# A change to a kernel

A Trainium2 kernel in raw Bass. Each change is traced through the code before it is run; then its result is given, and at the end why.

## The inputs

From the reference program:

~~~python
D_MODEL = 1024
BATCH = 1
SEQ = 512
DEPTH = 4
CHUNK = 64
N_META = 16
N_MIXERS = 3
N_POOL_LAYERS = (DEPTH + 2) // 3
N_DIFF_LAYERS = (DEPTH + 1) // 3
N_CONV_LAYERS = DEPTH // 3
POOL_WINDOWS = (2, 4, 8, 16)
POOL_GROUP = D_MODEL // len(POOL_WINDOWS)
DA_HEADS = 8
DA_HEAD_DIM = D_MODEL // (2 * DA_HEADS)
Q_BLOCK = 128
REL_BUCKETS = 32
REL_MAX_DIST = 128
CONV_WIDTH = 31
FFN_HIDDEN = ((8 * D_MODEL + 3 * 256 - 1) // (3 * 256)) * 256
RMS_EPS = 1e-6
LN_EPS = 1e-5
SUBLN_EPS = 1e-5
kernel_name = 'hybrid_pool_diffattn_conformer_trunk'
_drawn_inputs = setup_inputs
def setup_inputs(seed: int = 0) -> dict:
    key = jax.random.key(seed)
    ks = jax.random.split(key, 32)
    D, F = D_MODEL, FFN_HIDDEN
    return {
        'x': _normal(ks[0], (BATCH, SEQ, D), 1.0),
        'meta_tokens': _normal(ks[1], (N_META, D), 1.0),
        'norm_mix_g': 1.0 + _normal(ks[2], (DEPTH, D), 0.05),
        'norm_ffn_g': 1.0 + _normal(ks[3], (DEPTH, D), 0.05),
        'final_norm_g': 1.0 + _normal(ks[4], (D,), 0.05),
        'rel_bias_table': _normal(ks[5], (REL_BUCKETS, DA_HEADS), 0.5),
        'pool_w': _normal(ks[6], (N_POOL_LAYERS, len(POOL_WINDOWS), POOL_GROUP, POOL_GROUP), POOL_GROUP ** -0.5),
        'pool_b': _normal(ks[7], (N_POOL_LAYERS, D), 0.02),
        'pool_scale': 0.5 + _normal(ks[8], (N_POOL_LAYERS, D), 0.05),
        'attn_w_qkv': _normal(ks[9], (N_DIFF_LAYERS, D, 3 * D), D ** -0.5),
        'attn_w_o': _normal(ks[10], (N_DIFF_LAYERS, D, D), D ** -0.5),
        'attn_lambda_q1': _normal(ks[11], (N_DIFF_LAYERS, DA_HEAD_DIM), 0.1),
        'attn_lambda_k1': _normal(ks[12], (N_DIFF_LAYERS, DA_HEAD_DIM), 0.1),
        'attn_lambda_q2': _normal(ks[13], (N_DIFF_LAYERS, DA_HEAD_DIM), 0.1),
        'attn_lambda_k2': _normal(ks[14], (N_DIFF_LAYERS, DA_HEAD_DIM), 0.1),
        'attn_subln_g': 1.0 + _normal(ks[15], (N_DIFF_LAYERS, 2 * DA_HEAD_DIM), 0.05),
        'conv_w_in': _normal(ks[16], (N_CONV_LAYERS, D, 2 * D), D ** -0.5),
        'conv_b_in': _normal(ks[17], (N_CONV_LAYERS, 2 * D), 0.02),
        'conv_dw_w': _normal(ks[18], (N_CONV_LAYERS, CONV_WIDTH, D), CONV_WIDTH ** -0.5),
        'conv_dw_b': _normal(ks[19], (N_CONV_LAYERS, D), 0.02),
        'conv_ln_g': 1.0 + _normal(ks[20], (N_CONV_LAYERS, D), 0.05),
        'conv_ln_b': _normal(ks[21], (N_CONV_LAYERS, D), 0.02),
        'conv_w_out': _normal(ks[22], (N_CONV_LAYERS, D, D), D ** -0.5),
        'conv_b_out': _normal(ks[23], (N_CONV_LAYERS, D), 0.02),
        'ffn_w_gate': _normal(ks[24], (DEPTH, D, F), D ** -0.5),
        'ffn_w_up': _normal(ks[25], (DEPTH, D, F), D ** -0.5),
        'ffn_w_down': _normal(ks[26], (DEPTH, F, D), F ** -0.5),
    }
def setup_inputs(seed=0):
    import zlib
    import numpy as np
    out = dict(_drawn_inputs(seed))
    spreads = {}
    factors = {'conv_b_in': 6.062, 'conv_dw_b': 3.624, 'conv_ln_b': 6.416, 'conv_b_out': 4.35}
    for name, (base, spread) in spreads.items():
        noise = np.random.default_rng([zlib.crc32(name.encode()), seed]).standard_normal(out[name].shape)
        drawn = base * np.exp(spread * noise) if base else spread * noise
        out[name] = __import__('jax').numpy.asarray(drawn.astype(out[name].dtype))
    for name, factor in factors.items():
        out[name] = (out[name] * factor).astype(out[name].dtype)
    return out
~~~

## The kernel

This version passes the check below. Parts that the changes do not touch are left out, as marked.

~~~python
import math
from contextlib import ExitStack
import numpy as np
import concourse.bass as bass
from concourse import mybir
F32 = mybir.dt.float32
F32R = mybir.dt.float32r
I32 = mybir.dt.int32
ALU = mybir.AluOpType
ACT = mybir.ActivationFunctionType
ds = bass.ds
P = 128
D = 1024
SEQ = 512
META = 16
TOK = META + SEQ
HALF = TOK // 2
NB = D // P
PAIRS = NB // 2
NF = 2816 // P
HEADS = 8
# ... lines 22 to 30 left out
QT = SEQ // P
RMS_EPS, LN_EPS, SUBLN_EPS = 1e-6, 1e-5, 1e-5
LAM_INIT = 0.8 - 0.6 * math.exp(-0.3 * 1)
SLOT = 1024
SLOTS = 4
# ... lines 36 to 41 stand in the diff
REL_PITCH = 656
BIAS0 = META + 3 * P
(ROW_MIX, ROW_FFN, ROW_POOL_B, ROW_POOL_S, ROW_CONV_IN, ROW_DW, ROW_DWB, ROW_LNG, ROW_LNB,
 ROW_CONV_OUT, ROW_SUBLN) = 0, 4, 8, 10, 12, 14, 45, 46, 47, 48, 49
ROWS = 64
(R_POOL0, R_FFN0, R_ATTN, R_FFN1, R_CONV, R_LN, R_FFN2, R_POOL3, R_FFN3, R_FINAL) = range(10)
SUMS_BY_TENSOR = (R_POOL0, R_LN)
(H_IN, H_POOL0, H_FFN0, H_ATTN, H_FFN1, H_CONV, H_FFN2, H_POOL3, H_FFN3) = range(9)
# ... lines 50 to 57 left out
    runs = []
# ... lines 59 to 91 left out
class Memory:
    def __init__(self, nc, ctx):
# ... lines 94 to 97 left out
        new = Placer(nc, base, end)
# ... lines 99 to 105 left out
        self.ident = new("ident", [P, P])
# ... lines 107 to 111 left out
        self.tok_x = new("tok_x", [P, 8])
        self.tok_r = new("tok_r", [P, 8])
        self.tok_t = new("tok_t", [P, 8])
        self.tok_i = new("tok_i", [P, 8], I32)
        self.neg_lam = new("neg_lam", [P, 1])
# ... lines 117 to 120 left out
        new = Placer(nc, keep, end)
# ... lines 122 to 134 left out
        new = Placer(nc, keep, end)
# ... lines 136 to 141 left out
        new = Placer(nc, keep, end)
        self.bias = new("bias", [P, HEADS * TOK])
# ... lines 144 to 153 left out
        self.wt_hi = new("wt_hi", [P, 10 * P], F32R)
        self.wt_lo = new("wt_lo", [P, 10 * P], F32R)
        self.wtm_hi = new("wtm_hi", [META, 5, P], F32R)
        self.wtm_lo = new("wtm_lo", [META, 5, P], F32R)
        self.scores = new("scores", [P, 2, TOK])
        self.weights0 = new("weights0", [P, TOK])
        self.weights1 = new("weights1", [P, TOK])
        self.weights_meta = new("weights_meta", [P, P])
        self.o_rows = new("o_rows", [P, 5, P])
        self.o_sq = new("o_sq", [P, 5, P])
# ... lines 164 to 172 stand in the diff
        new = Placer(nc, keep, end)
        self.cv_a = new("cv_a", [P, TOK])
        self.cv_gate = new("cv_gate", [P, TOK])
        self.cv_sig = new("cv_sig", [P, TOK])
        self.cv_u = new("cv_u", [P, UPAD + TOK])
# ... lines 178 to 189 left out
        new = Placer(nc, conv_at, new.offset)
        self.tap_hi = new("tap_hi", [P, 2, TENSOR_TAPS, P], F32R)
        self.tap_lo = new("tap_lo", [P, 2, TENSOR_TAPS, P], F32R)
        new = Placer(nc, y_at, end)
        self.out_rows = new("out_rows", [P, QT, D])
        self.gain_rows = new("gain_rows", [P, D])
class Semaphores:
    def __init__(self, sem):
# ... lines 198 to 234 left out
        self.qkv_read = sem("qkv_read")
# ... lines 236 to 238 left out
        self.scores_read = sem("scores_read")
        self.exps_ready = sem("exps_ready")
        self.weights_ready = sem("weights_ready")
        self.turned = sem("turned")
        self.turned_hi = sem("turned_hi")
        self.turned_lo = sem("turned_lo")
# ... lines 245 to 251 stand in the diff
        self.vec_hi_ready = sem("vec_hi_ready")
        self.vec_lo_ready = sem("vec_lo_ready")
        self.u_ready = sem("u_ready")
        self.u_hi_ready = sem("u_hi_ready")
        self.u_lo_ready = sem("u_lo_ready")
# ... lines 257 to 267 left out
        self.out_ready = sem("out_ready")
def wait(eng, sem, value):
    if not (isinstance(value, int) and value <= 0):
        eng.wait_ge(sem, value)
def pool_sums(r):
# ... lines 273 to 282 stand in the diff
    cols, first = plan()
    tiles = len(cols)
    ctx = ExitStack()
    with ctx:
        m = Memory(nc, ctx)
        s = Semaphores(lambda name: ctx.enter_context(nc.semaphore(name)))
        raw_in = [ctx.enter_context(nc.semaphore(f"raw_in{i}")) for i in range(SLOTS)]
        ps = ctx.enter_context(nc.psum_tensor("ps", [P, 8, 512], F32))
        rel_dram = nc.dram_tensor("rel_scratch", [HEADS, P, REL_PITCH], F32, kind="Internal").ap()
# ... lines 292 to 301 left out
        def _(sp):
# ... lines 303 to 334 left out
            def load_out(name, w, split, per_round):
                t0 = first[name]
                per = per_round * len(split)
                with sp.Fori(0, NB // per_round) as i:
                    for c in range(per):
                        k0, n = sum(split[:c % len(split)]), split[c % len(split)]
# ... lines 341 to 347 left out
            for n, name in enumerate(("attn_lambda_q1", "attn_lambda_k1", "attn_lambda_q2", "attn_lambda_k2")):
                sp.dma_start(m.lam_rows[:, n, :], a[name].to_broadcast([P, HEAD_DIM])).then_inc(s.lam_in, 16)
# ... lines 350 to 376 left out
            sp.wait_ge(s.out_done, 16 * QT)
        @block.gpsimd
        def _(pool):
# ... lines 380 to 386 left out
            pool.drain()
            pool.affine_select(out=m.ident[:, :], in_=m.ident[:, :], compare_op=ALU.not_equal, fill=1.0, base=0,
                               pattern=[[-1, P]], channel_multiplier=1).then_inc(s.consts_ready, 1)
            def sum_squares(r, hn):
                wait(pool, s.token_sums, r)
                wait(pool, s.rstd_sums, r)
                pool.memset(m.sumsq[:, :], 0.0)
                with pool.Fori(0, NB) as d:
# ... lines 395 to 397 left out
                    pool.drain()
                    pool.tensor_tensor(m.sumsq[:, :], m.sumsq[:, :], m.square[:, :], ALU.add)\
                        .then_inc(s.sumsq_ready, 1)
                    pool.drain()
            pool.wait_ge(s.table_in, 16)
            pool.memset(m.rel[:, REL_N:], 0.0)
            for i0, n, b in bucket_runs():
                last = pool.tensor_copy(m.rel[:, i0:i0 + n], m.table[:, b:b + 1].to_broadcast([HEADS, n]))
            pool.drain().then_inc(s.rel_ready, 1)
            sum_squares(R_FFN0, H_POOL0)
            sum_squares(R_ATTN, H_FFN0)
            pool.wait_ge(s.tile_used, first["attn"])
            pool.wait_ge(s.rel_out, 16)
            pool.dma_start(m.bias[:, :].rearrange("p (h n) -> p h n", h=HEADS),
                           bass.AP(rel_dram.tensor, -REL0 - BIAS0, [[REL_PITCH - 1, P], [P * REL_PITCH, HEADS], [1, TOK]]))\
# ... lines 413 to 426 stand in the diff
            pool.drain()
            with pool.Fori(0, NB) as d:
                pool.wait_ge(s.cv_ready, d + 1)
                pool.tensor_tensor(m.cv_sum[:, :], m.cv_sum[:, :], blk(m.cv, d), ALU.add).then_inc(s.cv_summed, 1)
                pool.drain()
# ... lines 432 to 434 left out
            for t in (m.pool_y, m.pool_s0, m.pool_s1):
                last = pool.memset(t[:, :, 0:META], 0.0)
            last.then_inc(s.pool_ready, 1)
# ... lines 438 to 440 left out
        def _(pe):
            def chunk(bank, half, slot, col, x_hi, x_lo, begin, end):
                for w, xs in ((m.w_hi, (x_hi, x_lo)), (m.w_lo, (x_hi,))):
                    for n, x in enumerate(xs):
                        for hf in range(2):
                            mm = pe.matmul(ps[:, bank + hf, 0:half], w[:, slot, col:col + P], x(hf),
# ... lines 447 to 450 left out
            def sum_tokens(r, starts=(0, 128, 256, 384, TOK - P), bank=7):
                pe.wait_ge(s.sumsq_ready, NB * (pool_sums(r) + 1))
                for n, t in enumerate(starts):
                    mm = pe.matmul(ps[:, bank, n:n + 1], m.sumsq[:, t:t + P], m.ones[:, 0:1], start=True, stop=True)
                mm.then_inc(s.token_sums, 1)
            def sum_squares(r, square):
                nth = SUMS_BY_TENSOR.index(r)
                for j in range(PAIRS):
                    pe.wait_ge(s.square_pairs, PAIRS * nth + j + 1)
                    for n, t in enumerate((0, 128, 256, 384, TOK - P)):
                        mm = pe.matmul(ps[:, 7, n * PAIRS + j:n * PAIRS + j + 1], square[:, 2 * j, t:t + P],
                                       m.ones[:, 0:1], start=True, stop=True)
                mm.then_inc(s.token_sums, 1)
            def spread_rstd(r):
                pe.wait_ge(s.diag_ready, r + 1)
                for hf in range(2):
                    mm = pe.matmul(ps[:, 6 + hf, 0:HALF], m.ones[:, :], m.square[:, hf * HALF:(hf + 1) * HALF],
                                   start=True, stop=True)
                mm.then_inc(s.rstd_sums, 1)
            def pool_layer(name, r, hn):
# ... lines 471 to 476 left out
                for g in range(4):
# ... lines 478 to 485 left out
                    for mo in range(2):
                        for k in range(2):
                            mm = chunk(base + 2 * mo, HALF, t % SLOTS, k * 2 * P + mo * P,
                                       operand(m.y_hi, 2 * g + k, 0, HALF), operand(m.y_lo, 2 * g + k, 0, HALF),
                                       k == 0, k == 1)
                    mm.then_inc(s.tile_used, 1)
            def convolve(c, par):
                pe.wait_ge(s.taps_ready, c + 1)
                pe.wait_ge(s.u_lo_ready, c + 1)
                for tap in range(TENSOR_TAPS):
                    for n, (w, u) in enumerate(((m.tap_hi, m.u_hi), (m.tap_hi, m.u_lo), (m.tap_lo, m.u_hi))):
                        for hf in range(2):
                            mm = pe.matmul(ps[:, 4 * par + 2 + hf, 0:HALF], w[:, par, tap, :],
                                           u[:, par, tap + hf * HALF:tap + (hf + 1) * HALF],
                                           start=tap == 0 and n == 0, stop=tap == TENSOR_TAPS - 1 and n == 2)
                mm.then_inc(s.conv_done, 1)
            def pair_layer(name, n, e0, r, yn, hn, t0, half, conv=False):
                tile0 = first[name]
                def pairs(i, head):
                    for par in range(2):
# ... lines 506 to 510 left out
                        for c in range(2):
# ... lines 512 to 517 left out
                            for k in range(NB):
                                if head and par == 0 and c == 0:
                                    pe.wait_ge(s.y_ready, NB * yn + k + 1)
                                mm = chunk(base + 2 * c, half, t % SLOTS, k * P, operand(m.y_hi, k, t0, half),
                                           operand(m.y_lo, k, t0, half), k == 0, k == NB - 1)
                            mm.then_inc(s.tile_used, 1)
# ... lines 524 to 536 left out
            def out_layer(name, hn, x_hi, x_lo, split, per_round, ready, ready0, entry, t0=0, half=HALF):
                tile0 = first[name]
                per = per_round * len(split)
                def round_of(i, head):
                    for g in range(per_round):
                        base = 4 * (g % 2)
                        if head and g < 2:
                            pe.wait_ge(*entry[g])
                        else:
                            pe.wait_ge(s.h_ready, i * per_round + (NB * hn + g - 1))
                        k = 0
                        for c, n in enumerate(split):
                            t = tile0 + g * len(split) + c
                            pe.wait_ge(s.lo_ready, i * per + (t + 1))
                            for kk in range(n):
                                if head and g == 0:
                                    pe.wait_ge(ready, ready0 + k + 1)
                                mm = chunk(base, half, t % SLOTS, kk * P, operand(x_hi, k, t0, half),
                                           operand(x_lo, k, t0, half), k == 0, k == sum(split) - 1)
                                k += 1
                            mm.then_inc(s.tile_used, 1)
                round_of(0, True)
                with pe.Fori(1, NB // per_round) as i:
                    round_of(i, False)
# ... lines 561 to 565 left out
            def project(h, c, k0, k1):
                head = isinstance(h, int) and h == 0
                tile0 = first["attn"]
                if k0 == 0:
                    if head and c == 0:
                        pe.wait_ge(s.h_ready, NB * H_FFN0 + 7)
                    elif c == 2:
                        pe.wait_ge(s.qkv_read, h * 3 + 1)
                    elif not head:
                        pe.wait_ge(s.qkv_read, h * 3)
                for k in range(k0, k1):
                    t = tile0 + (c if c < 2 else 2 + k // 4)
                    kk = k if c < 2 else k % 4
                    if kk == 0:
                        pe.wait_ge(s.lo_ready, h * 4 + (t + 1))
                    if head and c == 0:
                        pe.wait_ge(s.y_ready, NB * 1 + k + 1)
                    mm = chunk((0, 2, 0)[c], HALF, t % SLOTS, kk * P, operand(m.y_hi, k, 0, HALF),
                               operand(m.y_lo, k, 0, HALF), k == 0, k == NB - 1)
                    if kk == (7 if c < 2 else 3):
                        mm.then_inc(s.tile_used, 1)
            def score(h, j):
                wait(pe, s.scores_read, h * 5 + j)
                q0 = META + j * P if j < QT else 0
# ... lines 590 to 607 stand in the diff
                    if j < QT:
                        for i in range(j + 1):
                            at = slice(wt_at(j) + i * P, wt_at(j) + (i + 1) * P)
                            parts.append((m.wt_hi[:, at], m.wt_lo[:, at], i + 1, P))
                    o = ps[:, 4, j * P:(j + 1) * P] if j < QT else ps[:, 5, 0:P]
                    for n, (hi, lo, vi, rows) in enumerate(parts):
                        for x, (w, v) in enumerate(((hi, m.v_hi), (lo, m.v_hi), (hi, m.v_lo))):
                            mm = pe.matmul(o, w, v[0:rows, vi, :], start=n == 0 and x == 0,
                                           stop=n == len(parts) - 1 and x == 2)
                mm.then_inc(s.pv_done, 1)
            def turn_rows(rows, meta):
                for i, tile in enumerate(rows):
                    pe.transpose(ps[:, 7, i * P:(i + 1) * P], tile, m.ident[:, :])
                pe.transpose(ps[:, 6, 0:P], meta, m.ident[:, :]).then_inc(s.turned, 1)
            def banks67_free(h, what):
                wait(pe, s.turned_lo, turn_number(h, what))
            def attention_step(h, proj, mid, old):
                h1, h2 = h - 1, h - 2
                if proj:
# ... lines 627 to 633 stand in the diff
                    project(h, 0, 2, 4)
                if mid:
                    pe.wait_ge(s.qk_ready, h1 * 2 + 2)
                    score(h1, 0)
                if proj:
                    project(h, 0, 4, 6)
                if old:
                    if mid:
                        pe.wait_ge(s.scores_read, h1 * 5 + 1)
                    pe.wait_ge(s.turned_lo, turn_number(h, "w3") + 1)
                    weights_times_v(h2)
                if proj:
# ... lines 646 to 649 left out
                if mid:
                    pe.wait_ge(s.qkv_read, h1 * 3 + 3)
# ... lines 652 to 655 left out
                if mid:
                    if old:
                        pe.wait_ge(s.o_copied, h2 + 1)
                    score(h1, 1)
                if proj:
                    project(h, 1, 2, 4)
                if old:
                    pe.wait_ge(s.o_scaled, h2 + 1)
                    banks67_free(h, "o")
                    turn_rows([m.o_rows[:, i, :] for i in range(QT)], m.o_rows[:, QT, :])
                if proj:
# ... lines 667 to 697 stand in the diff
                mm = pe.transpose(ps[:, 6, d * META:(d + 1) * META], m.meta_rows[:, d * P:(d + 1) * P],
                                  m.ident[0:META, 0:META])
            mm.then_inc(s.rows_turned, 1)
            for d in range(NB):
                wait(pe, s.h_ready, d - 5)
                for i in range(QT):
                    mm = pe.transpose(ps[:, d % 6, i * P:(i + 1) * P], m.x_rows[:, i, d * P:(d + 1) * P],
                                      m.ident[:, :])
                mm.then_inc(s.rows_turned, 1)
            pe.wait_ge(s.vec_in, 16 * 11)
            for d in range(NB):
                mm = pe.transpose(ps[:, 7, d * ROWS:(d + 1) * ROWS], m.vec_rows[:, d * P:(d + 1) * P],
                                  m.ident[0:ROWS, 0:ROWS])
            mm.then_inc(s.rows_turned, 1)
            pe.wait_ge(s.vec_ready, 1)
            pool_layer("pool0", R_POOL0, H_POOL0)
            ffn(0, R_FFN0, 0, H_POOL0)
            attention_step(0, True, False, False)
            attention_step(1, True, True, False)
            with pe.Fori(2, HEADS) as h:
# ... lines 718 to 725 stand in the diff
            for hf in range(2):
                mm = pe.matmul(ps[:, 4 + hf, 0:HALF], m.ones[:, :], m.cv_sum[:, hf * HALF:(hf + 1) * HALF],
                               start=True, stop=True)
            mm.then_inc(s.cv_sums, 1)
            sum_squares(R_LN, m.cv_square)
            spread_rstd(R_LN)
            out_layer("conv_out", H_CONV, m.cv_hi, m.cv_lo, (8,), 4, s.cv_lo_ready, 0,
# ... lines 733 to 737 left out
            for i in range(QT):
                if i == 3:
                    pe.wait_ge(s.rstd_ready, R_FINAL + 1)
                for d in range(NB):
                    col = d * TOK + META + i * P
                    mm = pe.transpose(ps[:, 2 * i + d // 4, (d % 4) * P:(d % 4 + 1) * P], m.h[:, col:col + P],
                                      m.ident[:, :])
                mm.then_inc(s.out_turned, 1)
# ... lines 746 to 756 left out
        def _(act):
            def split_hi(t, i, per, n):
# ... lines 759 to 764 left out
                act.activation(m.w_hi[:, slot, 0:n], m.w_raw[:, slot, 0:n], ACT.Copy).then_inc(s.hi_ready, 1)
# ... lines 766 to 799 left out
            def ffn(layer, hn, yn, row, t0=0, n=TOK):
                f0 = NF * layer
                def pair(f):
# ... lines 803 to 805 left out
                    act.activation(blk(m.hid_hi, f, t0, n), m.hid[:, 0:n], ACT.Copy).then_inc(s.hid_hi_ready, 1)
                rounds(f"up{layer}", NF, 2, NF // 2, pair)
                rounds(f"down{layer}", NB, 4, NB // 2,
                       lambda d: None if row is None else y_hi(d, hn, yn, row, 0, TOK))
            def exponentials(h, j):
                rows = P if j < QT else META
                keys = META + (j + 1) * P if j < QT else META
# ... lines 813 to 827 stand in the diff
                if mid:
                    wait(act, s.scores_done, h1 * 5)
                    for c, (hi, x) in enumerate(((m.q_hi, m.q), (m.k_hi, m.k))):
# ... lines 831 to 845 stand in the diff
                                           accum_out=m.o_ss[:, j:j + 1])
                    e.then_inc(s.o_squares, 1)
                if mid:
                    act.wait_ge(s.turned, turn_number(h, "v") + 1)
                    act.activation(m.v_hi[:, 1:, :], ps[:, 7, :].rearrange("p (j e) -> p j e", j=QT), ACT.Copy)
                    act.activation(m.v_hi[0:META, 0, :], ps[0:META, 6, 0:P], ACT.Copy).then_inc(s.turned_hi, 1)
                if proj:
                    split_hi(t0 + 3, h, 4, 512)
                if mid:
                    exponentials(h1, 1)
                if old:
                    act.wait_ge(s.turned, turn_number(h, "o") + 1)
                    act.activation(blk(m.o_hi, h2, META, SEQ), ps[:, 7, :], ACT.Copy, scale=m.sub_gain[:, 0:1])
                    act.activation(blk(m.o_hi, h2, 0, META), ps[:, 6, 0:META], ACT.Copy, scale=m.sub_gain[:, 0:1])\
                       .then_inc(s.turned_hi, 1)
                if proj:
# ... lines 862 to 875 stand in the diff
            act.wait_ge(s.lam_sums, 1)
            act.activation(m.lam_s[:, 2:4], m.lam_s[:, 0:2], ACT.Exp).then_inc(s.lam_exps, 1)
            pool_layer("pool0", 0, H_POOL0, 0, ROW_FFN + 0, 0, TOK)
            ffn(0, H_FFN0, 1, ROW_MIX + 1)
            attention_step(0, True, False, False)
            attention_step(1, True, True, False)
            with act.Fori(2, HEADS) as h:
                attention_step(h, True, True, True)
            attention_step(HEADS, False, True, True)
            attention_step(HEADS + 1, False, False, True)
            rounds("attn_out", NB, 1, 2, lambda d: y_hi(d, H_ATTN, 2, ROW_FFN + 1, 0, TOK))
            ffn(1, H_FFN1, 3, ROW_MIX + 2)
            def conv_gate(c):
# ... lines 889 to 894 left out
                wait(act, s.conv_done, c - 1)
                act.activation(m.u_hi[:, par, :], m.cv_u[:, :], ACT.Copy).then_inc(s.u_hi_ready, 1)
                for tap in range(TENSOR_TAPS):
                    for dst, w in ((m.tap_hi, m.vec_hi), (m.tap_lo, m.vec_lo)):
                        e = act.activation(dst[:, par, tap, :], m.ident[:, :], ACT.Copy,
                                           scale=w[:, ds(c * ROWS + (ROW_DW + tap), 1)].bitcast(F32))
# ... lines 901 to 903 left out
            act.activation(m.vec_hi[:, :], m.vec[:, :], ACT.Copy).then_inc(s.vec_hi_ready, 1)
# ... lines 905 to 907 left out
            for c in range(NB):
                act.wait_ge(s.cv_scaled, c + 1)
                act.activation(blk(m.cv, c), blk(m.cv, c), ACT.Silu, scale=vec_col(ROW_LNG, c),
                               bias=vec_col(ROW_LNB, c)).then_inc(s.cv_silu_ready, 1)
                act.wait_ge(s.cv_silu_ready, c + 1)
                act.activation(blk(m.cv_hi, c), blk(m.cv, c), ACT.Copy).then_inc(s.cv_hi_ready, 1)
# ... lines 914 to 918 left out
        def _(dve):
            def split_lo(t, i, per, n):
# ... lines 921 to 924 left out
                dve.tensor_tensor(m.w_lo[:, slot, 0:n], m.w_raw[:, slot, 0:n],
                                  m.w_hi[:, slot, 0:n].bitcast(F32), ALU.subtract).then_inc(s.lo_ready, 1)
# ... lines 927 to 931 left out
            def rsqrt(x, r, n):
                t = m.tok_t[:, 0:n]
                dve.drain()
                dve.tensor_scalar(m.tok_i[:, 0:n], x.bitcast(I32), 1, None, ALU.logical_shift_right)
                dve.drain()
                dve.tensor_scalar(r.bitcast(I32), m.tok_i[:, 0:n], -1, RSQRT_SEED, ALU.mult, ALU.add)
                for _ in range(3):
                    dve.drain()
                    dve.scalar_tensor_tensor(out=t, in0=r, scalar=-0.5, in1=r, op0=ALU.mult, op1=ALU.mult)
                    dve.drain()
                    dve.tensor_tensor(t, t, x, ALU.mult)
                    dve.drain()
                    dve.scalar_tensor_tensor(out=r, in0=t, scalar=1.5, in1=r, op0=ALU.add, op1=ALU.mult)
                dve.drain()
            def add_squares(r, j, square):
                dve.wait_ge(s.square_ready, NB * SUMS_BY_TENSOR.index(r) + 2 * j + 2)
                a, b = square[:, 2 * j, :], square[:, 2 * j + 1, :]
                dve.tensor_tensor(a, a, b, ALU.add).then_inc(s.square_pairs, 1)
# ... lines 950 to 988 left out
            def pool_layer(name, which, r, gain, hn, yn, row, t0, n):
                tile0 = first[name]
                def pool_group(g):
# ... lines 992 to 1014 left out
                    dve.tensor_tensor(pooled[:, :, 0:win - 1], src[:, :, short], m.pool_y[:, :, short],
                                      ALU.subtract).then_inc(s.pooled_ready, 1)
# ... lines 1017 to 1020 left out
                def residual(g):
# ... lines 1022 to 1027 left out
                    dve.drain()
# ... lines 1029 to 1041 left out
            def out_rounds(name, per_group, n_rounds, half, t0, bank_bias, yn, row):
                def add(d):
# ... lines 1044 to 1047 left out
                    hd = halves(blk(m.h, d, t0, 2 * half))
# ... lines 1049 to 1058 left out
            def ffn(layer, r, yn, row, t0=0, half=HALF):
                f0, e0, n = NF * layer, NF * layer + (NB if layer >= 2 else 0), 2 * half
                parity = [0]
                def pair(f):
# ... lines 1063 to 1072 left out
                    dve.tensor_tensor(m.hid[:, 0:n], m.silu[:, 0:n], m.up[:, 0:n], ALU.mult).then_inc(s.hid_ready, 1)
                    dve.wait_ge(s.hid_hi_ready, f + (f0 + 1))
                    dve.tensor_tensor(blk(m.hid_lo, f, t0, n), m.hid[:, 0:n], blk(m.hid_hi, f, t0, n).bitcast(F32),
                                      ALU.subtract).then_inc(s.hidden_ready, 1)
                rounds(f"up{layer}", NF, 2, NF // 2, pair, lambda: rstd_of(r, RMS_EPS))
                out_rounds(f"down{layer}", 4, NB // 2, half, t0, None, yn, row)
            def row_maxima(h, j):
                rows = P if j < QT else META
                keys = META + (j + 1) * P if j < QT else META
                col = BIAS0 - META - j * P if j < QT else BIAS0
                dve.drain()
# ... lines 1084 to 1088 left out
                for c in range(2):
                    n = min(keys, 512)
                    dve.tensor_tensor_reduce(out=m.scores[0:rows, c, 0:n], in0=ps[0:rows, 4 + c, 0:n],
                                             in1=m.bias_cur[0:rows, col:col + n], scale=1.0, scalar=LOWEST,
                                             op0=ALU.add, op1=ALU.max, accum_out=m.row_max[0:rows, c:c + 1])
                dve.drain()
# ... lines 1095 to 1101 stand in the diff
                    dve.drain()
                dve.tensor_scalar(m.neg_max[0:rows, :], top[0:rows, :], -1.0, None, ALU.mult)\
                   .then_inc(s.scores_read, 1)
            def combine(h, j):
                rows = P if j < QT else META
# ... lines 1107 to 1132 stand in the diff
                                         in1=halves(m.rstd[:, :]), op0=ALU.mult, op1=ALU.mult)\
                   .then_inc(s.qkv_read, 1)
            def attention_step(h, proj, mid, old):
                h1, h2 = h - 1, h - 2
                t0 = first["attn"]
                if mid:
                    for c, (lo, hi, x) in enumerate(((m.q_lo, m.q_hi, m.q), (m.k_lo, m.k_hi, m.k))):
                        dve.wait_ge(s.qk_hi_ready, h1 * 2 + (c + 1))
# ... lines 1141 to 1147 stand in the diff
                    split_lo(t0 + 2, h, 4, 512)
                if mid:
                    combine(h1, 0)
                if proj:
                    if isinstance(h, int) and h == 0:
                        rstd_of(R_ATTN, RMS_EPS)
                    dve.drain()
# ... lines 1155 to 1165 stand in the diff
                                      m.v_hi[:, 1:, :].bitcast(F32), ALU.subtract)
                    dve.tensor_tensor(m.v_lo[0:META, 0, :], ps[0:META, 6, 0:P], m.v_hi[0:META, 0, :].bitcast(F32),
                                      ALU.subtract).then_inc(s.turned_lo, 1)
                    row_maxima(h1, 1)
                if proj:
                    split_lo(t0 + 3, h, 4, 512)
                if mid:
                    combine(h1, 1)
                if old:
                    dve.wait_ge(s.turned_hi, turn_number(h, "o") + 1)
                    dve.scalar_tensor_tensor(out=blk(m.o_lo, h2, META, SEQ), in0=ps[:, 7, :],
                                             scalar=m.sub_gain[:, 0:1], in1=blk(m.o_hi, h2, META, SEQ).bitcast(F32),
                                             op0=ALU.mult, op1=ALU.subtract)
                    dve.scalar_tensor_tensor(out=blk(m.o_lo, h2, 0, META), in0=ps[:, 6, 0:META],
                                             scalar=m.sub_gain[:, 0:1], in1=blk(m.o_hi, h2, 0, META).bitcast(F32),
                                             op0=ALU.mult, op1=ALU.subtract).then_inc(s.turned_lo, 1)
                if mid:
# ... lines 1183 to 1205 stand in the diff
            dve.tensor_copy(m.h[:, :].rearrange("p (d n) -> p d n", d=NB)[:, :, 0:META],
                            ps[:, 6, 0:NB * META].rearrange("p (d n) -> p d n", d=NB))
            for d in range(NB):
                dve.wait_ge(s.rows_turned, d + 2)
# ... lines 1210 to 1216 left out
            for n in range(2):
                dve.drain()
# ... lines 1219 to 1244 left out
            def conv_block(c):
# ... lines 1246 to 1253 left out
                dve.drain()
                dve.wait_ge(s.sig_ready, c + 1)
                dve.scalar_tensor_tensor(out=m.cv_u[:, UPAD:], in0=m.cv_a[:, :], scalar=vec_col(ROW_CONV_IN, c),
                                         in1=m.cv_sig[:, :], op0=ALU.add, op1=ALU.mult).then_inc(s.u_ready, 1)
                dve.drain()
                sums = (blk(m.cv, c), m.cv_odd[:, :])
                for n, tap in enumerate(range(TENSOR_TAPS, TAPS)):
# ... lines 1261 to 1265 left out
                    else:
                        if n % 2 == 0:
                            dve.drain()
                        dve.scalar_tensor_tensor(out=sums[n % 2], in0=u, scalar=vec_col(ROW_DW + tap, c),
                                                 in1=sums[n % 2], op0=ALU.mult, op1=ALU.add)
                    if n == 3:
                        dve.wait_ge(s.u_hi_ready, c + 1)
                        dve.tensor_tensor(m.u_lo[:, par, :], m.cv_u[:, :], m.u_hi[:, par, :].bitcast(F32),
                                          ALU.subtract).then_inc(s.u_lo_ready, 1)
                    if n == 9 and not (isinstance(c, int) and c == 0):
                        add_products(c - 1, 1 - par)
                dve.drain()
# ... lines 1278 to 1282 left out
            dve.drain()
# ... lines 1284 to 1329 left out
~~~

## The check

Each version is built for the chip and then run in the instruction-level simulator with its race detector on. The run must end, and the outputs must be finite and agree with the reference within bounds. A version can fail by a data race, a semaphore race, a deadlock, NaN or inf, wrong values, a read of memory that it has not written, or a refusal by the build. The simulator fills memory that was never written with NaN and refuses most reads of bytes that still belong to an earlier tile. The race detector takes semaphore waits and drains, with what follows from them, as order. Queue order serves between TensorE's matmuls and transposes, except in the row-tile case below; on another engine it does not order a compute instruction's write after an earlier compute instruction's read, whatever the distance. It also counts as data races, when nothing orders them, two engines on one PSUM bank and 32-partition quadrant, reads included; two matmuls from different row tiles of one tiling mode into one bank and quadrant; and two Pool instructions in which different Q7 cores both read or both write the same 16 partitions, the cores being counted from each operand's start partition. A wait on an engine's compute instruction covers its earlier compute instructions. Most reads of SBUF or PSUM bytes last written under another tensor's name are refused, padding included.

## Change 1, to the kernel above

~~~diff
--- before.py
+++ after.py
@@ -36,6 +36,7 @@
 DOWN_SPLIT = (6, 6, 5, 5)
 MASKED = -1e30
 LOWEST = -3e38
+REST = (HALF, HALF + META)
 RSQRT_SEED = 0x5F3759DF
 REL0 = -(TOK - 1)
 REL_N = P - REL0
@@ -164,9 +165,13 @@
         self.row_max = new("row_max", [P, 2])
         self.row_max1 = new("row_max1", [P, 2])
         self.neg_max = new("neg_max", [P, 2])
-        self.row_sum = new("row_sum", [P, 2])
-        self.row_rcp = new("row_rcp", [P, 2])
-        self.row_scale = new("row_scale", [P, 2])
+        self.row_sum = new("row_sum", [P, 10])
+        self.row_ratio = new("row_ratio", [P, 1])
+        self.row_scale = new("row_scale", [P, 5])
+        self.o_x = new("o_x", [P, 5])
+        self.o_r = new("o_r", [P, 5])
+        self.o_t = new("o_t", [P, 5])
+        self.o_i = new("o_i", [P, 5], I32)
         self.o_ss = new("o_ss", [P, 8])
         self.o_hi = new("o_hi", [P, NB * TOK], F32R)
         self.o_lo = new("o_lo", [P, NB * TOK], F32R)
@@ -245,7 +250,9 @@
         self.pv_done = sem("pv_done")
         self.o_copied = sem("o_copied")
         self.o_squares = sem("o_squares")
+        self.o_guessed = sem("o_guessed")
         self.o_scaled = sem("o_scaled")
+        self.row_scales = sem("row_scales")
         self.square_ready = sem("square_ready")
         self.square_pairs = sem("square_pairs")
         self.sig_ready = sem("sig_ready")
@@ -273,10 +280,10 @@
     return sum(x not in SUMS_BY_TENSOR for x in range(r))
 def turn_number(h, what):
     if isinstance(h, int) and h == 1:
-        return {"v": 0, "w0": 1, "w1": 2, "w2": 3}[what]
+        return {"v": 0, "w01": 1, "w2": 2}[what]
     if isinstance(h, int) and h == HEADS + 1:
-        return 6 * h - 8 + {"w3": 0, "o": 1}[what]
-    return h * 6 + ({"w3": 0, "v": 1, "o": 2, "w0": 3, "w1": 4, "w2": 5}[what] - 8)
+        return 5 * h - 7 + {"w3": 0, "o": 1}[what]
+    return h * 5 + ({"w3": 0, "v": 1, "o": 2, "w01": 3, "w2": 4}[what] - 7)
 def wt_at(j):
     return P * (j * (j + 1) // 2)
 def trunk(nc, a, out):
@@ -413,14 +420,34 @@
                 .then_inc(s.bias_in, 16)
             pool.memset(m.weights_meta[:, :], 0.0)
             pool.memset(m.o_ss[:, :], 1.0)
+            pool.memset(m.row_sum[:, :], 1.0)
             pool.wait_ge(s.bias_in, 16)
             for hd in range(HEADS):
                 pool.memset(m.bias[0:CHUNK, hd * TOK + BIAS0 + CHUNK:(hd + 1) * TOK], MASKED)
             pool.drain()
             pool.tensor_copy(m.bias_cur[:, :], m.bias[:, 0:TOK]).then_inc(s.bias_cur_ready, 1)
+            def scale_rows(hd):
+                x, r, t = m.o_x[:, :], m.o_r[:, :], m.o_t[:, :]
+                pool.wait_ge(s.o_guessed, hd + 1)
+                for step in range(3):
+                    if step > 0:
+                        pool.drain()
+                    pool.tensor_tensor(t, r, r, ALU.mult)
+                    pool.drain()
+                    pool.tensor_tensor(t, t, x, ALU.mult)
+                    pool.drain()
+                    pool.tensor_scalar(t, t, -0.5, 1.5, ALU.mult, ALU.add)
+                    pool.drain()
+                    pool.tensor_tensor(r, t, r, ALU.mult)
+                pool.drain()
+                pool.tensor_tensor(m.o_rows[:, :, :], m.o_rows[:, :, :],
+                                   r.rearrange("p (j o) -> p j o", o=1).to_broadcast([P, 5, P]), ALU.mult)\
+                    .then_inc(s.o_scaled, 1)
             with pool.Fori(1, HEADS) as hd:
                 pool.wait_ge(s.scores_read, hd * 5)
                 pool.tensor_copy(m.bias_cur[:, :], m.bias[:, ds(hd * TOK, TOK)]).then_inc(s.bias_cur_ready, 1)
+                scale_rows(hd - 1)
+            scale_rows(HEADS - 1)
             sum_squares(R_FFN1, H_ATTN)
             sum_squares(R_CONV, H_FFN1)
             pool.memset(m.cv_sum[:, :], 0.0)
@@ -590,18 +617,22 @@
                 keys = META + (j + 1) * P if j < QT else META
                 for c in range(2):
                     rows = slice(c * HEAD_DIM, (c + 1) * HEAD_DIM)
-                    for b, k0, k1 in ((4 + c, 0, min(keys, 512)), (6 + c, 512, keys)):
+                    for b, col, k0, k1 in ((4 + c, 0, 0, min(keys, 512)), (2, REST[c], 512, keys)):
                         if k1 > k0:
                             for n, (q, k) in enumerate(((m.q_hi, m.k_hi), (m.q_lo, m.k_hi), (m.q_hi, m.k_lo))):
-                                mm = pe.matmul(ps[:, b, 0:k1 - k0], q[rows, q0:q0 + P], k[rows, k0:k1],
+                                mm = pe.matmul(ps[:, b, col:col + k1 - k0], q[rows, q0:q0 + P], k[rows, k0:k1],
                                                start=n == 0, stop=n == 2)
                 mm.then_inc(s.scores_done, 1)
-            def turn_weights(h, j):
-                w = (m.weights0, m.weights1)[j % 2]
-                pe.wait_ge(s.weights_ready, h * 5 + (j + 1))
-                for i in range(j + 1):
-                    pe.transpose(ps[:, 7, i * P:(i + 1) * P], w[:, META + i * P:META + (i + 1) * P], m.ident[:, :])
-                return pe.transpose(ps[:, 6, 0:P], w[:, 0:P], m.ident[:, :])
+            def turn_weights(h, tiles_j):
+                col = 0
+                for n, j in enumerate(tiles_j):
+                    w = (m.weights0, m.weights1)[j % 2]
+                    pe.wait_ge(s.weights_ready, h * 5 + (j + 1))
+                    for i in range(j + 1):
+                        pe.transpose(ps[:, 7, col:col + P], w[:, META + i * P:META + (i + 1) * P], m.ident[:, :])
+                        col += P
+                    mm = pe.transpose(ps[:, 6, n * P:(n + 1) * P], w[:, 0:P], m.ident[:, :])
+                return mm
             def weights_times_v(h):
                 for j in range(QT + 1):
                     parts = [(m.wtm_hi[:, j, :], m.wtm_lo[:, j, :], 0, META)]
@@ -627,7 +658,7 @@
                     project(h, 0, 0, 2)
                 if old:
                     banks67_free(h, "w3")
-                    turn_weights(h2, 3)
+                    turn_weights(h2, (3,))
                     pe.wait_ge(s.weights_ready, h2 * 5 + 5)
                     pe.transpose(ps[:, 6, P:2 * P], m.weights_meta[:, :], m.ident[:, :]).then_inc(s.turned, 1)
                 if proj:
@@ -667,31 +698,28 @@
                     project(h, 1, 4, 6)
                 if mid:
                     score(h1, 2)
-                    banks67_free(h, "w0")
-                    turn_weights(h1, 0).then_inc(s.turned, 1)
                 if proj:
                     project(h, 1, 6, 8)
                     if isinstance(h, int) and h == 0:
                         spread_rstd(R_ATTN)
                 if mid:
-                    pe.wait_ge(s.turned_lo, turn_number(h, "w0") + 1)
+                    banks67_free(h, "w01")
+                    turn_weights(h1, (0, 1)).then_inc(s.turned, 1)
+                if proj:
+                    project(h, 2, 0, 2)
+                if mid:
+                    if proj:
+                        pe.wait_ge(s.qkv_read, h * 3 + 2)
                     score(h1, 3)
                 if proj:
-                    project(h, 2, 0, 2)
-                if mid:
-                    pe.wait_ge(s.scores_read, h1 * 5 + 4)
-                    turn_weights(h1, 1).then_inc(s.turned, 1)
-                if proj:
-                    project(h, 2, 2, 4)
+                    project(h, 2, 2, 5)
                 if mid:
                     score(h1, 4)
                 if proj:
-                    project(h, 2, 4, 6)
+                    project(h, 2, 5, 8)
                 if mid:
                     banks67_free(h, "w2")
-                    turn_weights(h1, 2).then_inc(s.turned, 1)
-                if proj:
-                    project(h, 2, 6, 8)
+                    turn_weights(h1, (2,)).then_inc(s.turned, 1)
             pe.wait_ge(s.consts_ready, 1)
             pe.wait_ge(s.x_in, 16 * (QT + 1))
             for d in range(NB):
@@ -718,8 +746,8 @@
                 attention_step(h, True, True, True)
             attention_step(HEADS, False, True, True)
             attention_step(HEADS + 1, False, False, True)
-            out_layer("attn_out", H_ATTN, m.o_hi, m.o_lo, (8,), 4, s.turned_lo, 6 * HEADS - 1 - NB + 1,
-                      [(s.turned_lo, 6 * HEADS), (s.turned_lo, 6 * HEADS)])
+            out_layer("attn_out", H_ATTN, m.o_hi, m.o_lo, (8,), 4, s.turned_lo, 5 * HEADS - NB,
+                      [(s.turned_lo, 5 * HEADS), (s.turned_lo, 5 * HEADS)])
             ffn(1, R_FFN1, 2, H_ATTN)
             pair_layer("conv_in", NB, 2 * NF, R_CONV, 3, H_FFN1, 0, HALF, conv=True)
             pe.wait_ge(s.cv_summed, NB)
@@ -813,15 +841,16 @@
                 act.wait_ge(s.scores_read, h * 5 + (j + 1))
                 for c in range(2):
                     e = act.activation(m.scores[0:rows, c, 0:keys], m.scores[0:rows, c, 0:keys], ACT.Exp,
-                                       bias=m.neg_max[0:rows, c:c + 1], accum_out=m.row_sum[0:rows, c:c + 1])
+                                       bias=m.neg_max[0:rows, c:c + 1], accum_out=m.row_sum[0:rows, 5 * c + j:5 * c + j + 1])
                 e.then_inc(s.exps_ready, 1)
-            def weights_hi(h, what, j):
+            def weights_hi(h, what, j0, j1):
                 act.wait_ge(s.turned, turn_number(h, what) + 1)
-                act.activation(m.wt_hi[:, wt_at(j):wt_at(j + 1)], ps[:, 7, 0:(j + 1) * P], ACT.Copy)
-                e = act.activation(m.wtm_hi[:, j, :], ps[0:META, 6, 0:P], ACT.Copy)
-                if j == 3:
-                    e = act.activation(m.wtm_hi[:, QT, :], ps[0:META, 6, P:2 * P], ACT.Copy)
-                e.then_inc(s.turned_hi, 1)
+                at = slice(wt_at(j0), wt_at(j1 + 1))
+                last = j1 + 1 + (j1 == 3)
+                act.activation(m.wt_hi[:, at], ps[:, 7, 0:at.stop - at.start], ACT.Copy)
+                act.activation(m.wtm_hi[:, j0:last, :],
+                               ps[0:META, 6, 0:(last - j0) * P].rearrange("p (j e) -> p j e", e=P), ACT.Copy)\
+                   .then_inc(s.turned_hi, 1)
             def attention_step(h, proj, mid, old):
                 h1, h2 = h - 1, h - 2
                 t0 = first["attn"]
@@ -831,15 +860,18 @@
                         act.wait_ge(s.qkv_read, h1 * 3 + (c + 1))
                         act.activation(hi[:, :], x[:, :], ACT.Copy).then_inc(s.qk_hi_ready, 1)
                 if old:
-                    weights_hi(h, "w3", 3)
+                    weights_hi(h, "w3", 3, 3)
                 if proj:
                     split_hi(t0 + 2, h, 4, 512)
                 if mid:
                     exponentials(h1, 0)
                 if old:
                     act.wait_ge(s.pv_done, h2 + 1)
-                    act.activation(m.o_rows[:, 0:QT, :], ps[:, 4, :].rearrange("p (j e) -> p j e", j=QT), ACT.Copy)
-                    act.activation(m.o_rows[:, QT, :], ps[:, 5, 0:P], ACT.Copy).then_inc(s.o_copied, 1)
+                    act.wait_ge(s.row_scales, h2 + 1)
+                    for j in range(QT + 1):
+                        e = act.activation(m.o_rows[:, j, :], ps[:, 4 + j // QT, (j % QT) * P:(j % QT + 1) * P],
+                                           ACT.Copy, scale=m.row_scale[:, j:j + 1])
+                    e.then_inc(s.o_copied, 1)
                     act.wait_ge(s.o_copied, h2 + 1)
                     for j in range(QT + 1):
                         e = act.activation(m.o_sq[:, j, :], m.o_rows[:, j, :], ACT.Square,
@@ -862,14 +894,13 @@
                     split_hi(t0 + 4, h, 4, SLOT)
                 if mid:
                     exponentials(h1, 2)
-                    weights_hi(h, "w0", 0)
+                    weights_hi(h, "w01", 0, 1)
                 if proj:
                     split_hi(t0 + 5, h, 4, SLOT)
                 if mid:
                     exponentials(h1, 3)
-                    weights_hi(h, "w1", 1)
                     exponentials(h1, 4)
-                    weights_hi(h, "w2", 2)
+                    weights_hi(h, "w2", 2, 2)
             for t in range(2):
                 split_hi(t, 0, 0, cols[t])
             squares(s.h_ready, 0, m.h, m.x_square)
@@ -1095,7 +1126,7 @@
                 if keys > 512:
                     top = m.row_max1
                     for c in range(2):
-                        dve.tensor_tensor_reduce(out=m.scores[:, c, 512:keys], in0=ps[:, 6 + c, 0:keys - 512],
+                        dve.tensor_tensor_reduce(out=m.scores[:, c, 512:keys], in0=ps[:, 2, REST[c]:REST[c] + keys - 512],
                                                  in1=m.bias_cur[:, col + 512:col + keys], scale=1.0,
                                                  scalar=m.row_max[:, c:c + 1], op0=ALU.add, op1=ALU.max,
                                                  accum_out=m.row_max1[:, c:c + 1])
@@ -1107,26 +1138,26 @@
                 keys = META + (j + 1) * P if j < QT else META
                 w = (m.weights0, m.weights1)[j % 2] if j < QT else m.weights_meta
                 dve.wait_ge(s.exps_ready, h * 5 + (j + 1))
-                dve.reciprocal(m.row_rcp[0:rows, :], m.row_sum[0:rows, :])
+                dve.reciprocal(m.row_ratio[0:rows, :], m.row_sum[0:rows, 5 + j:6 + j])
                 dve.drain()
-                dve.tensor_scalar(m.row_scale[0:rows, 0:1], m.row_rcp[0:rows, 1:2], m.neg_lam[0:rows, 0:1], None,
-                                  ALU.mult)
-                dve.tensor_scalar(m.scores[0:rows, 0, 0:keys], m.scores[0:rows, 0, 0:keys], m.row_rcp[0:rows, 0:1],
-                                  None, ALU.mult)
+                dve.tensor_scalar(m.row_ratio[0:rows, :], m.row_ratio[0:rows, :], m.row_sum[0:rows, j:j + 1],
+                                  m.neg_lam[0:rows, 0:1], ALU.mult, ALU.mult)
                 dve.drain()
                 dve.scalar_tensor_tensor(out=w[0:rows, 0:keys], in0=m.scores[0:rows, 1, 0:keys],
-                                         scalar=m.row_scale[0:rows, 0:1], in1=m.scores[0:rows, 0, 0:keys],
+                                         scalar=m.row_ratio[0:rows, 0:1], in1=m.scores[0:rows, 0, 0:keys],
                                          op0=ALU.mult, op1=ALU.add).then_inc(s.weights_ready, 1)
-            def weights_lo(h, what, j):
+                if j == QT:
+                    wait(dve, s.o_copied, h)
+                    dve.reciprocal(m.row_scale[:, :], m.row_sum[:, 0:5]).then_inc(s.row_scales, 1)
+            def weights_lo(h, what, j0, j1):
                 dve.wait_ge(s.turned_hi, turn_number(h, what) + 1)
-                at = slice(wt_at(j), wt_at(j + 1))
-                dve.tensor_tensor(m.wt_lo[:, at], ps[:, 7, 0:(j + 1) * P], m.wt_hi[:, at].bitcast(F32), ALU.subtract)
-                e = dve.tensor_tensor(m.wtm_lo[:, j, :], ps[0:META, 6, 0:P], m.wtm_hi[:, j, :].bitcast(F32),
-                                      ALU.subtract)
-                if j == 3:
-                    e = dve.tensor_tensor(m.wtm_lo[:, QT, :], ps[0:META, 6, P:2 * P],
-                                          m.wtm_hi[:, QT, :].bitcast(F32), ALU.subtract)
-                e.then_inc(s.turned_lo, 1)
+                at = slice(wt_at(j0), wt_at(j1 + 1))
+                last = j1 + 1 + (j1 == 3)
+                dve.tensor_tensor(m.wt_lo[:, at], ps[:, 7, 0:at.stop - at.start], m.wt_hi[:, at].bitcast(F32),
+                                  ALU.subtract)
+                dve.tensor_tensor(m.wtm_lo[:, j0:last, :],
+                                  ps[0:META, 6, 0:(last - j0) * P].rearrange("p (j e) -> p j e", e=P),
+                                  m.wtm_hi[:, j0:last, :].bitcast(F32), ALU.subtract).then_inc(s.turned_lo, 1)
             def read_projection(h, c, x, scale):
                 dve.wait_ge(s.tile_used, h * 4 + (first["attn"] + (1, 2, 4)[c]))
                 dve.scalar_tensor_tensor(out=halves(x[:, :]), in0=banks((0, 2, 0)[c], HALF), scalar=scale,
@@ -1141,7 +1172,7 @@
                         dve.tensor_tensor(lo[:, :], x[:, :], hi[:, :].bitcast(F32), ALU.subtract)\
                            .then_inc(s.qk_ready, 1)
                 if old:
-                    weights_lo(h, "w3", 3)
+                    weights_lo(h, "w3", 3, 3)
                 if mid:
                     row_maxima(h1, 0)
                 if proj:
@@ -1155,11 +1186,12 @@
                     read_projection(h, 0, m.q, HEAD_DIM ** -0.5)
                 if old:
                     dve.wait_ge(s.o_squares, h2 + 1)
-                    dve.tensor_scalar(m.tok_x[:, 0:5], m.o_ss[:, 0:5], 1.0 / P, SUBLN_EPS, ALU.mult, ALU.add)
-                    rsqrt(m.tok_x[:, 0:5], m.tok_r[:, 0:5], 5)
-                    dve.tensor_tensor(m.o_rows[:, :, :], m.o_rows[:, :, :],
-                                      m.tok_r[:, 0:5].rearrange("p (j o) -> p j o", o=1).to_broadcast([P, 5, P]),
-                                      ALU.mult).then_inc(s.o_scaled, 1)
+                    dve.tensor_scalar(m.o_x[:, :], m.o_ss[:, 0:5], 1.0 / P, SUBLN_EPS, ALU.mult, ALU.add)
+                    dve.drain()
+                    dve.tensor_scalar(m.o_i[:, :], m.o_x[:, :].bitcast(I32), 1, None, ALU.logical_shift_right)
+                    dve.drain()
+                    dve.tensor_scalar(m.o_r[:, :].bitcast(I32), m.o_i[:, :], -1, RSQRT_SEED, ALU.mult, ALU.add)\
+                       .then_inc(s.o_guessed, 1)
                 if mid:
                     dve.wait_ge(s.turned_hi, turn_number(h, "v") + 1)
                     dve.tensor_tensor(m.v_lo[:, 1:, :], ps[:, 7, :].rearrange("p (j e) -> p j e", j=QT),
@@ -1183,23 +1215,22 @@
                     row_maxima(h1, 2)
                 if proj:
                     split_lo(t0 + 4, h, 4, SLOT)
-                if mid:
-                    weights_lo(h, "w0", 0)
+                if proj:
+                    read_projection(h, 1, m.k, 1.0)
+                if mid:
+                    weights_lo(h, "w01", 0, 1)
                     combine(h1, 2)
-                if proj:
-                    read_projection(h, 1, m.k, 1.0)
-                if mid:
                     row_maxima(h1, 3)
                 if proj:
                     split_lo(t0 + 5, h, 4, SLOT)
                 if mid:
-                    weights_lo(h, "w1", 1)
                     combine(h1, 3)
                     row_maxima(h1, 4)
                     combine(h1, 4)
-                    weights_lo(h, "w2", 2)
                 if proj:
                     read_projection(h, 2, m.v, 1.0)
+                if mid:
+                    weights_lo(h, "w2", 2, 2)
             for t in range(2):
                 split_lo(t, 0, 0, cols[t])
             dve.wait_ge(s.rows_turned, 1)
~~~

### Trace

1. The diff, hunk by hunk.
- `REST = (HALF, HALF + META)` = (264, 280): PSUM column starts.
- Memory: `row_sum` [P,10], `row_ratio`, `row_scale` [P,5], and `o_x`, `o_r`, `o_t`, `o_i`; `row_rcp` goes.
- Semaphores `o_guessed` and `row_scales`.
- `turn_number`: five turns a head, with w0 and w1 merged.
- Pool: memset of `row_sum`, and `scale_rows` after each `bias_cur` copy.
- `score`: keys from 512 on go to bank 2 at `REST[c]` instead of banks 6+c.
- `turn_weights` takes several j.
- PE step: reordered turns and projection, with a new `qkv_read` wait.
- `out_layer`: constants 5*HEADS - NB and 5*HEADS.
- ACT: sums in columns 5c+j, merged `weights_hi`, and o copies with `scale=m.row_scale`.
- DVE: row maxima read bank 2; combine uses a ratio; `row_scales`; the Newton steps move to Pool; reordered step.

2. Space and operands. The DVE `tensor_scalar` takes two fp32 [rows,1] pointer scalars, `row_sum` and `neg_lam`. The Trainium skill's page "DVE: scalar operands, raw-bit mode, write accounting and state across instructions" asks only that their dtypes agree, and they do. Every Pool operand in `scale_rows` is in SBUF.

3. Turn numbers. h=1: v 0, w01 1, w2 2. h=2: w3 = 10+0-7 = 3, v 4, o 5, w01 6, w2 7. h=3: w3 = 8. h=8: w2 = 37. h=9: w3 = 45-7 = 38, o = 39. The total is 40. `out_layer` waits for 32+k+1: k=7 gives 40, and k=6 gives 39 while o of head 6 is finished at count 36. The entry wait is 40. The counts agree.

4. Merged turns. w01 puts j=0 at bank 7 columns 0:128 and j=1 at 128:384; `wt_at(0)`=0 and `wt_at(2)`=384, so the ACT copy of 384 columns matches. The meta parts sit at bank 6, 0:128 and 128:256, for `wtm_hi[:,0:2]`. For w3, `last`=5, so `3:5` takes 256 columns, matching the `weights_meta` transpose at P:2P. For w2, `last`=3. Could `combine(h1,2)` overwrite `weights0` before the j=0 transpose has read it? DVE runs `weights_lo(h, "w01", 0, 1)` first, which waits on `turned_hi`, hence on `turned`. `combine(h1,3)` follows for `weights1` likewise.

5. `row_sum` and the arithmetic. Who writes column 4 on rows 16 to 127? Pool's memset to 1.0 comes before the drain and `bias_cur_ready`; the wait for that in `row_maxima` is among left-out lines, and the neighbouring `o_ss` memset is published the same way. Weights are p0 + p1 * (s0 * neg_lam / s1), which is s0 times the normalised row. ACT multiplies by 1/s0 from `row_scale`. For `row_scale`, ACT waits `row_scales` h2+1, given in the previous step; DVE rewrites it after `wait(dve, s.o_copied, h)`, where h is that head, so head 1 waits for 1. `row_ratio` is rewritten after the `dve.drain()` at the start of each intervening `row_maxima`.

6. `scale_rows`. DVE finishes `o_x` and `o_r` and increments `o_guessed`, with drains between the dependent instructions. Pool's t and r steps are all separated by drains; every operand starts at partition 0, so the same Q7 core owns the same rows. Can DVE rewrite `o_r` for the next head while Pool still reads it? PE waits `o_scaled` before turning o, and DVE waits `turned_hi` for o in that step. Pool copies `bias_cur` for hd before waiting for `o_guessed` hd, and head hd-1 is guessed in step hd+1, so no cycle forms.

7. Deadlock in the new order, step h=2. PE: score(1,2), K projection, w01 needing `weights_ready` 7 from `combine(1,1)`, V chunks 0 to 1, `qkv_read` 8, score(1,3). DVE: row_maxima(1,2), `split_lo(t0+4)`, K read (the increment to 8), w01, combine(1,2), row_maxima(1,3). ACT: exp 2, w01, split t0+5, exp 3, exp 4, w2. Each wait points to something earlier in the other list. V's `tile_used` increments at k=3 and k=7 survive the (2,5) and (5,8) partition.

8. Bank 2 against projections. K's projection fills banks 2 and 3, columns 0:264. Score 3 writes bank 2 after `pe.wait_ge(s.qkv_read, h * 3 + 2)`, so DVE has read K. DVE then reads columns 264:296 in row_maxima(h1,3); the next K projection first waits `qkv_read` (h+1)*3, the V read, which stands later on DVE. V uses banks 0 and 1. In step 8 there is no projection. So bank 2 has no cross-engine conflict.

9. Bank 2 inside `score`, by hand for j=3: keys=16+512=528, so k1-k0=16.
- c=0: `rows` = 0:64. Three matmuls go to bank 4, then three to `ps[:, 2, 264:280]`, from operand partitions 0 to 63.
- c=1: `rows` = 64:128. Three matmuls go to bank 5, then three to `ps[:, 2, 280:296]`, from partitions 64 to 127.

Columns are disjoint, and the `start` of c=1 clears bits only after c=0's group has been issued in full. Does queue order then suffice? The operands start at partition 0 and at 64 with K=64, so these are different row tiles of one tiling mode. The removed text used `6 + c`, a separate bank for each c. Now both write bank 2 on all 128 partitions, hence in all four quadrants. The Trainium skill's page "PSUM — Partial Sum Buffer" says different row tiles may not access one PSUM bank at the same time and that software must synchronise them; disjoint columns do not help, as collisions go by bank and quadrant.

10. Is anything between them to order them? Between the last c=0 matmul into bank 2 and the first c=1 one stand only the three bank 5 matmuls, themselves of the second row tile. The sole increment, `mm.then_inc(s.scores_done, 1)`, comes after the loop, and no wait is inside it. The check takes queue order between TensorE's matmuls and transposes except across row tiles of one tiling mode in one bank and quadrant. The finding holds, on every head, first at score(0,3) in `attention_step(1, True, True, False)`.

11. Weighing. Counts, handshakes, buffer reuse and arithmetic close in the printed lines. The row-tile conflict depends on no timing: two row tiles write bank 2 with nothing ordering them, and it is met at head 0, j=3, before any output. The forecast is a data race in PSUM bank 2, between the c=0 and c=1 remainder matmuls of `score`.

Verdict before the run: it fails with a data race (chance of passing: 4 in 100).

### Result

The version failed with a data race.

~~~text
PsumBankConflict: PSUM bank conflict (core 0): PE WRITE(ps) and the earlier PE WRITE(ps) both use PSUM bank 2, partitions 0-31, and nothing orders them: the earlier instruction is PE instruction #3634 and engine PE is only synchronized with PE instructions through #3611. PSUM collision: two Tensor Engine matmuls from different row tiles (stationary operands at SBUF partitions 0 and 64, tiling mode 64x128) write the same PSUM bank quadrant (partitions 0-127 and 0-127) without ordering. The PE array runs different row tiles of one tiling mode concurrently; on trn2 this is NRT error 1004 (PSUM_COLLISION) at 4 or more fp32 columns per matmul and silently wrong sums at 1-2 columns.
Prior Instruction I-2700 :  PE Matmult out=[dt.float32@ps_set+1288:[[4096, 128], [1, 16]]] in=[dt.float32r@k_lo_96_set+512:[[528, 64], [1, 16]], dt.float32r@q_hi_93_set+400:[[528, 64], [1, 128]]] start_tensor_calc=False stop_tensor_calc=True tile_size=(64, 128) tile_position=(0, 0) 
Current Instruction I-2704 :  PE Matmult out=[dt.float32@ps_set+1304:[[4096, 128], [1, 16]]] in=[dt.float32r@k_hi_95_set+34304:[[528, 64], [1, 16]], dt.float32r@q_hi_93_set+34192:[[528, 64], [1, 128]]] start_tensor_calc=True stop_tensor_calc=False tile_size=(64, 128) tile_position=(64, 0) 
~~~

## Why change 1 failed

Another version passed the same check. Against the failing version:

~~~diff
--- before.py
+++ after.py
@@ -36,7 +36,6 @@
 DOWN_SPLIT = (6, 6, 5, 5)
 MASKED = -1e30
 LOWEST = -3e38
-REST = (HALF, HALF + META)
 RSQRT_SEED = 0x5F3759DF
 REL0 = -(TOK - 1)
 REL_N = P - REL0
@@ -617,7 +616,7 @@
                 keys = META + (j + 1) * P if j < QT else META
                 for c in range(2):
                     rows = slice(c * HEAD_DIM, (c + 1) * HEAD_DIM)
-                    for b, col, k0, k1 in ((4 + c, 0, 0, min(keys, 512)), (2, REST[c], 512, keys)):
+                    for b, col, k0, k1 in ((4 + c, 0, 0, min(keys, 512)), (2 + c, HALF, 512, keys)):
                         if k1 > k0:
                             for n, (q, k) in enumerate(((m.q_hi, m.k_hi), (m.q_lo, m.k_hi), (m.q_hi, m.k_lo))):
                                 mm = pe.matmul(ps[:, b, col:col + k1 - k0], q[rows, q0:q0 + P], k[rows, k0:k1],
@@ -1126,7 +1125,7 @@
                 if keys > 512:
                     top = m.row_max1
                     for c in range(2):
-                        dve.tensor_tensor_reduce(out=m.scores[:, c, 512:keys], in0=ps[:, 2, REST[c]:REST[c] + keys - 512],
+                        dve.tensor_tensor_reduce(out=m.scores[:, c, 512:keys], in0=ps[:, 2 + c, HALF:HALF + keys - 512],
                                                  in1=m.bias_cur[:, col + 512:col + keys], scale=1.0,
                                                  scalar=m.row_max[:, c:c + 1], op0=ALU.add, op1=ALU.max,
                                                  accum_out=m.row_max1[:, c:c + 1])
~~~

`score` runs c=0 with `rows` 0:64 and c=1 with `rows` 64:128, so the two stationary `q` operands occupy different row tiles. At j=3, keys = 528. The tuple `(2, REST[c], 512, keys)` then sends both 16-column remainders to bank 2, at columns 264 and 280.

The ids confirm it. I-2700 writes element 1288 = 2·512 + 264 and is c=0's last matmul, with `k_lo`. I-2704 writes 1304 = 2·512 + 280 and is c=1's first, with `k_hi` and its offset 34304 = 64·528 + 512. Only c=1's three bank 5 matmuls fit between them, and `mm.then_inc(s.scores_done, 1)` comes after the loop.

The deciding rule is in the message, in the check's text and on the PSUM skill page: TensorE queue order does not cover different row tiles of one tiling mode in one bank and quadrant. Disjoint columns do not help. The old `6 + c` gave each c its own bank.

The repair's `(2 + c, HALF, 512, keys)` and the matching read `ps[:, 2 + c, HALF:HALF + keys - 512]` restore that. This cures the fault. Bank 3's projected K is already read under `pe.wait_ge(s.qkv_read, h * 3 + 2)`.

A chip could be harmed: the PSUM page reports error 1004 from 4 fp32 columns per matmul when such writes collide, and here there are 16. Whether these two would meet in time, with three 512-column bank 5 matmuls between them, is not shown (not run on a chip).

The trace in hindsight. The forecast was right, and by the real cause. Step 9 decided it: it placed both remainders in bank 2 with operand partitions 0 to 63 and 64 to 127. Step 10 found only the three bank 5 matmuls between them.

The recount agrees on 36 floats against 6, the 40 turns, `weights_ready` 7, `qkv_read` 8, and columns 264:280 and 280:296.

Step 5 rested on a left-out line, the wait on `bias_cur_ready`. The passing version keeps the merged turns, the ratio weights, `scale_rows` and the reordered step, so its pass settles for the simulator the doubts that steps 2 to 7 closed. Step 8's wait now guards banks 2 and 3.

To carry over. When matmul outputs are moved into a shared PSUM bank, compare the start partitions of the stationary operands of every writer. If the row tiles differ within one tiling mode, disjoint columns and TensorE queue order do not make the shared bank and quadrant safe.
